# A change to a kernel

A Trainium2 kernel in raw Bass. Each change is traced through the code before it is run; then its result is given, and at the end why.

## The inputs

From the reference program:

~~~python
D_MODEL = 1024
BATCH = 1
SEQ = 1024
DEPTH = 1
DEC_BATCH = 8
DEC_SEQ = 1
PAST_LEN = 1024
PAGE_SIZE = 128
HEAD_DIM = 64
MIX_W = D_MODEL
RET_W = MIX_W // 2
ATT_W = MIX_W - RET_W
H_RET = RET_W // HEAD_DIM
H_ATT = ATT_W // HEAD_DIM
PROJ_SPLITS = [RET_W, 2 * RET_W, 3 * RET_W, 4 * RET_W, 4 * RET_W + ATT_W, 4 * RET_W + 2 * ATT_W]
N_PROJ = 4 * RET_W + 3 * ATT_W
RET_CHUNK = 128
DIL_BRANCHES = ((128, 1), (512, 4), (2048, 16))
MAX_WINDOW = 2048
N_KEYS = 128
N_EXPERTS = N_KEYS * N_KEYS
PEER_HEADS = 8
PEER_QDIM = 128
PEER_HALF = PEER_QDIM // 2
PEER_TOPK = 16
PEER_BLOCK = 128
EPS = 1e-6
F32 = jnp.float32
kernel_name = "hymba_retention_dilated_peer_step"
_drawn_inputs = setup_inputs
def setup_inputs(seed: int = 0) -> dict:
    key = jax.random.key(seed)
    ks = jax.random.split(key, 20)
    win = min(MAX_WINDOW, PAST_LEN)
    def nrm(k, shape, s):
        return jax.random.normal(k, shape, F32) * s
    return {
        "x_prompt": nrm(ks[0], (BATCH, SEQ, D_MODEL), 1.0),
        "x_sample": nrm(ks[1], (DEC_BATCH, DEC_SEQ, D_MODEL), 1.0),
        "c_prompt": nrm(ks[2], (BATCH, D_MODEL), 1.0),
        "c_sample": nrm(ks[3], (DEC_BATCH, D_MODEL), 1.0),
        "state_ret": nrm(ks[4], (DEPTH, DEC_BATCH, H_RET, HEAD_DIM, HEAD_DIM), 0.5),
        "cache_win_k": nrm(ks[5], (DEPTH, DEC_BATCH, win, H_ATT, HEAD_DIM), 1.0),
        "cache_win_v": nrm(ks[6], (DEPTH, DEC_BATCH, win, H_ATT, HEAD_DIM), 1.0),
        "w_ada": nrm(ks[7], (DEPTH, D_MODEL, 6 * D_MODEL), 0.5 * D_MODEL ** -0.5),
        "b_ada": nrm(ks[8], (DEPTH, 6 * D_MODEL), 0.02),
        "g_norm1": 1.0 + nrm(ks[9], (DEPTH, D_MODEL), 0.02),
        "w_in": nrm(ks[10], (DEPTH, D_MODEL, N_PROJ), D_MODEL ** -0.5),
        "g_qn": 1.0 + nrm(ks[11], (DEPTH, H_ATT, HEAD_DIM), 0.02),
        "g_kn": 1.0 + nrm(ks[12], (DEPTH, H_ATT, HEAD_DIM), 0.02),
        "g_ret": 1.0 + nrm(ks[13], (DEPTH, H_RET, HEAD_DIM), 0.02),
        "w_out": nrm(ks[14], (DEPTH, MIX_W, D_MODEL), MIX_W ** -0.5),
        "g_norm2": 1.0 + nrm(ks[15], (DEPTH, D_MODEL), 0.02),
        "w_pq": nrm(ks[16], (DEPTH, D_MODEL, PEER_HEADS * PEER_QDIM), D_MODEL ** -0.5),
        "sub_keys": nrm(ks[17], (DEPTH, PEER_HEADS, 2, N_KEYS, PEER_HALF), PEER_HALF ** -0.5),
        "peer_u": nrm(ks[18], (DEPTH, N_EXPERTS, D_MODEL), D_MODEL ** -0.5),
        "peer_v": nrm(ks[19], (DEPTH, N_EXPERTS, D_MODEL), PEER_HEADS ** -0.5),
    }
def setup_inputs(seed=0):
    import zlib
    import numpy as np
    out = dict(_drawn_inputs(seed))
    spreads = {}
    factors = {'g_norm1': 2.92, 'g_qn': 24.403, 'g_kn': 8.238, 'g_ret': 8.0, 'g_norm2': 22.192}
    for name, (base, spread) in spreads.items():
        noise = np.random.default_rng([zlib.crc32(name.encode()), seed]).standard_normal(out[name].shape)
        drawn = base * np.exp(spread * noise) if base else spread * noise
        out[name] = __import__('jax').numpy.asarray(drawn.astype(out[name].dtype))
    for name, factor in factors.items():
        out[name] = (out[name] * factor).astype(out[name].dtype)
    return out
~~~

## The kernel

This version passes the check below. Parts that the changes do not touch are left out, as marked.

~~~python
from contextlib import ExitStack
import numpy as np
import concourse.bass as bass
from concourse import mybir
F32 = mybir.dt.float32
U32 = mybir.dt.uint32
ALU = mybir.AluOpType
ACT = mybir.ActivationFunctionType
AX = mybir.AxisListType.X
ds = bass.ds
P = 128
D = 1024
KT = D // P
T = 1024 // P
B = 8
NC9 = B + 1
H = 8
HD = 64
HW = H * HD
G = H // 2
VA = HD + 1
SPAN = 2 * 1024 - P
NPROJ = 7
CHUNKS = NPROJ + 2
WBUF = 3
NB = 4
CK = 2
ORDER = (4, 5, 0, 1, 2, 3, 6)
EPS = 1e-6
MASKED = -1e30
LOWEST = -3e38
HP = 8
# ... lines 33 to 39 stand in the diff
NSEL = 256
ADA_COLS = 512
ADA_CHUNKS = 6 * D // ADA_COLS
def halves(keys):
    return [slice(0, 512), slice(512, keys)] if keys > 512 else [slice(0, keys)]
def build(nc, a):
    with ExitStack() as whole:
        def sem(name):
            return whole.enter_context(nc.semaphore(name))
        psA = whole.enter_context(nc.psum_tensor("pairA", [P, 1024], F32))
        psS = whole.enter_context(nc.psum_tensor("pairS", [P, 1024], F32))
        psT = whole.enter_context(nc.psum_tensor("pairT", [P, 1024], F32))
        psO = [whole.enter_context(nc.psum_tensor(f"bank{6 + i}", [P, 512], F32)) for i in range(2)]
        def keep(name, shape, dt=F32):
            return whole.enter_context(nc.sbuf_tensor("sb_" + name, shape, dt))
        ident = keep("ident", [P, P])
        tabs = keep("tabs", [P, 6, KT, NC9])
        subk = keep("subk", [P, HP, 2 * NK])
        sc_s = keep("sc_s", [HP * B, 2 * NK])
        w = [keep(f"w{i}", [P, CK, 512]) for i in range(NB)]
        x = keep("x", [P, D])
        s_w = [sem(f"weights{i}") for i in range(NB)]
        s_x = sem("x_loaded")
        early = (w, s_w, x, s_x)
        with ExitStack() as before:
            wd = [before.enter_context(nc.sbuf_tensor(f"sb_wd{i}", [P, KT, 512], F32)) for i in range(WBUF)]
            xs = before.enter_context(nc.sbuf_tensor("sb_xs", [B, D], F32))
# ... lines 67 to 69 left out
            condition(nc, a, sem, psT, psO, ident, tabs, subk, sample)
            decode(nc, a, sem, psA, psS, psT, psO, ident, tabs, subk, sc_s, sample, early)
        layer(nc, a, sem, psA, psS, psT, psO, ident, tabs, subk, sc_s, early)
def condition(nc, a, sem, psT, psO, ident, tabs, subk, sample):
    ps = [psT[:, 0:512], psT[:, 512:1024]]
    with ExitStack() as ctx:
        def sb(name, shape, dt=F32):
            return ctx.enter_context(nc.sbuf_tensor("ad_" + name, shape, dt))
# ... lines 78 to 98 left out
        def _(sp):
            sp.dma_start(cT[:], a["cT"]).then_inc(s_c, 16)
            sp.dma_start(ident[:], a["c_ident"]).then_inc(s_ident, 16)
# ... lines 102 to 124 left out
        def _(pe):
            def turn_ada(c):
                pe.wait_ge(s_arow, c + 1)
                for m in range(4):
                    col = (c * 4 + m) * NC9
                    last = pe.transpose(psO[1][:, col:col + NC9], arow[c % 2][0:NC9, m * P:(m + 1) * P],
                                        ident[0:NC9, 0:NC9])
# ... lines 132 to 146 left out
        def _(dve):
            steps = [0]
            def step(ins):
                steps[0] += 1
                ins.then_inc(s_chain, 1)
                dve.wait_ge(s_chain, steps[0])
# ... lines 153 to 157 left out
            for n, (sc, sh, gt) in enumerate(((1, 0, 2), (4, 3, 5))):
                gb = gnT[:, n, :].unsqueeze(2).to_broadcast([P, KT, NC9])
                step(dve.scalar_tensor_tensor(out=tabs[:, 3 * n, :, :], in0=sec[sc], scalar=1.0, in1=gb,
# ... lines 161 to 164 left out
def decode(nc, a, sem, psA, psT2, psT, psO, ident, tabs, subk, sc_s, sample, early):
    psS = [psA, psT2]
    ps = [psT[:, 0:512], psT[:, 512:1024]]
    BH = B * H
# ... lines 169 to 172 left out
    with ExitStack() as ctx:
        def sb(name, shape, dt=F32):
            return ctx.enter_context(nc.sbuf_tensor("de_" + name, shape, dt))
        w, s_w, xs, s_xs = sample
        xns = sb("xns", [B, D])
        h2s = sb("h2s", [B, D])
        junk = h2s
        rows = sb("rows", [NC9, 3, D])
        gts = sb("gts", [B, D])
# ... lines 182 to 185 left out
        mixs = sb("mixs", [B, D])
# ... lines 187 to 205 left out
        part = sb("part", [BH, HD])
        srg = sb("srg", [BH, HD])
        mix = sb("mix", [BH, 2, HD])
        S = sb("S", [BH, NSEL + 1])
# ... lines 210 to 287 left out
        def _(pool):
# ... lines 289 to 307 left out
            pool.dma_start(a["h2"][0:3, :].rearrange("(o r) n -> o r n", o=1), rows[B:NC9, :, :]).then_inc(s_st, 16)
            pool.wait_ge(s_h2, 2)
            pool.dma_start(a["x_mid"][T * P:T * P + B, :], xms[:]).then_inc(s_st, 16)
            pool.dma_start(a["h2"][T * P:T * P + B, :], h2s[:]).then_inc(s_st, 16)
# ... lines 312 to 356 left out
        def _(pe):
            pe.wait_ge(s_xn, 1)
            for k in range(KT):
                last = pe.transpose(psO[0][:, k * B:(k + 1) * B], xns[:, k * P:(k + 1) * P], ident[0:B, 0:B])
# ... lines 361 to 370 left out
            for n, sec_no in enumerate((2, 3, 4, 5)):
                if n >= 2:
                    pe.wait_ge(s_rowc, n - 1)
                for k in range(KT):
                    last = pe.transpose(psS[n % 2][0:NC9, k * P:(k + 1) * P], tabs[:, sec_no, k, :], ident[:])
                last.then_inc(s_rows, 1)
            pe.wait_ge(s_aq, 1)
            pe.transpose(psO[0][:, 0:BH], aq2[:].rearrange("p e d -> p (e d)"), ident[0:BH, 0:BH]).then_inc(s_aT, 1)
# ... lines 379 to 388 left out
            for j in range(2):
                last = pe.transpose(psO[0][:, j * BH:(j + 1) * BH], S[:, j * P:(j + 1) * P], ident[0:BH, 0:BH])
# ... lines 391 to 401 left out
            for k in range(KT):
                last = pe.transpose(psO[1][:, k * B:(k + 1) * B], mixs[:, k * P:(k + 1) * P], ident[0:B, 0:B])
# ... lines 404 to 414 left out
            for k in range(KT):
                last = pe.transpose(psO[1][:, k * B:(k + 1) * B], h2s[:, k * P:(k + 1) * P], ident[0:B, 0:B])
            last.then_inc(s_sp, 1)
            pe.wait_ge(s_sa, 1)
            for half in range(2):
                c = CHUNKS + half
                pe.wait_ge(s_w[c % WBUF], 16 * (c // WBUF + 1))
                for k in range(KT):
                    last = pe.matmul(psS[1][0:B, half * 512:half * 512 + 512], h2sT[:, k, :], w[c % WBUF][:, k, :],
# ... lines 424 to 426 left out
            for h in range(HP):
                last = pe.transpose(psO[1][:, h * B:(h + 1) * B], q_s[:, h * P:(h + 1) * P], ident[0:B, 0:B])
# ... lines 429 to 435 left out
        def _(dve):
            steps = [0]
            def step(ins):
                steps[0] += 1
                ins.then_inc(s_ch, 1)
                dve.wait_ge(s_ch, steps[0])
            def norm(src, n):
                step(dve.tensor_tensor_reduce(junk[:], src[:], src[:], 1.0, 0.0, ALU.mult, ALU.add, stB[:, 0:1]))
                dve.tensor_scalar(stB[:, 1:2], stB[:, 0:1], 1.0 / D, EPS, ALU.mult, ALU.add).then_inc(s_var, 1)
# ... lines 445 to 519 left out
def layer(nc, a, sem, psA, psS, psT, psO, ident, tabs, subk, sc_s, early):
    GROUPS = TOPK // GRP
    STEPS = HP * GROUPS
    N = T * HP
# ... lines 524 to 562 left out
    with ExitStack() as ctx:
        def sb(name, shape, dt=F32):
            return ctx.enter_context(nc.sbuf_tensor("pr_" + name, shape, dt))
# ... lines 566 to 570 left out
        h2b = kTva[:, 0:B * D].rearrange("p (b d) -> p b d", b=B)
        dist = sb("dist", [P, 1024])
        count = sb("count", [P, 1024])
        mask = sb("mask", [P, P])
        gk = sb("gk", [P, HW])
        wend = sb("wend", [P, H])
        qst = sb("qst", [P, H])
        cdecay = sb("cdecay", [P, G])
        qkscale = sb("qkscale", [P, 2 * H])
        gqT = sb("gqT", [P, G])
        gretT = sb("gretT", [P, KT])
        hT = sb("hT", [P, KT, P])
        qk = sb("qk", [P, 2 * HW])
        rows4 = sb("rows4", [P, 4, HW])
        gt1row = rows4[:, 0:2, :].rearrange("p a c -> p (a c)")
        b2row = rows4[:, 2:4, :].rearrange("p a c -> p (a c)")
        turned = sb("turned", [P, 3, G, P])
        rqT, kwT, aqT = (turned[:, i] for i in range(3))
        mixT = turned[:, 0:2].rearrange("p a g i -> p (a g) i")
        state = sb("state", [P, G, P])
        sp = [sb(f"sp{i}", [P, 1024]) for i in range(2)]
        pt = sb("pt", [P, 1024])
        st = sb("st", [P, 64])
        ss, var, std, rstd = (st[:, i:i + 1] for i in range(4))
        ssx, varx, stdx, rstdx = ([st[:, 4 + 4 * u + i:5 + 4 * u + i] for u in range(2)] for i in range(4))
        nmax = st[:, 16:24]
        rden = st[:, 24:32]
        mu = st[:, 32:40]
# ... lines 599 to 605 stand in the diff
        sc = sb("sc", [P, 2 * NK])
        work = sb("work", [P, 256])
        cand = sb("cand", [P, TOPK, TOPK])
        hit = cand
        top = sb("top", [P, 3, TOPK])
        pos = sb("pos", [P, 3, TOPK], U32)
        half_pos = sb("half_pos", [P, 2, TOPK], U32)
        half_f = sb("half_f", [P, 2, TOPK])
# ... lines 614 to 620 stand in the diff
        dot = sb("dot", [P, TOPK])
        act_h = sb("act_h", [P, TOPK])
        expert_s = sb("expert_s", [ROWS_S, TOPK])
        delta_s = sb("delta_s", [ROWS_S, TOPK])
# ... lines 625 to 633 stand in the diff
        hTB = sp[0][:].rearrange("p (k i) -> p k i", k=KT)
        def x_of(t):
            return pt if t in SECOND else x
        def hT_of(t):
            return hTB if t in SECOND else hT[:]
        def qk_of(t):
            return raw[:, 0:2, :].rearrange("p a c -> p (a c)") if t in SECOND else qk[:]
        def rows_of(t):
            return raw[:, 2:6, :] if t in SECOND else rows4[:]
        s_const = sem("layer_const_loaded")
        s_init = sem("layer_buffers_set")
        s_rows = sem("rows_loaded")
        s_varx = sem("x_variance")
        s_stdx = sem("x_deviation")
        s_var = sem("variance")
        s_std = sem("deviation")
        s_xT = sem("x_turned")
        s_xTA = sem("x_turned_read")
        s_wu = sem("weights_used")
        s_pjB = sem("second_projected")
        s_evB = sem("second_projection_read")
        s_av = sem("values_staged")
        s_rk = sem("second_retention_rows_weighed")
        s_xn = sem("x_normed")
        s_T = sem("turned_in_psum")
        s_TA = sem("turned_read_act")
        s_TD = sem("turned_read_dve")
        s_pj = sem("projected")
        s_evA = sem("projection_read_act")
        s_evD = sem("projection_read_dve")
        s_qkn = sem("qk_normed")
        s_rs = sem("ret_scores")
        s_sT = sem("ret_scores_masked")
        s_state = sem("ret_state")
        s_S = sem("att_scores")
        s_nm = sem("att_max")
        s_P = sem("att_probs")
        s_PT = sem("att_probs_weighted")
        s_pv = sem("att_output")
        s_gated = sem("ret_gated")
        s_mix = sem("mixed")
        s_xm = sem("x_mid_chunk")
        s_h2 = sem("h2_ready")
        s_q = sem("queries_copied")
        s_owk = sem("stored_wk")
        s_owv = sem("stored_wv")
        s_oxm = sem("stored_x_mid")
        s_oret = sem("stored_state")
        s_ch = sem("dve_step")
        s_sc = sem("peer_scores")
# ... lines 684 to 690 stand in the diff
        s_gelu = sem("gelu")
        s_coef = sem("expert_weights")
        s_dg = sem("values_weighted")
        s_free = sem("ring_free")
        s_y = sem("peer_summed")
        s_yT = sem("peer_sum_copied")
        s_yb = sem("peer_sum_turned_back")
        s_out = sem("y_ready")
        s_xmid = sem("x_mid_loaded")
        s_st = sem("y_stored")
        s_tops = sem("sample_experts_chosen")
        s_ges = sem("sample_gates_exp")
        s_gts = sem("sample_gates")
        s_xs = sem("sample_experts_stored")
        s_xl = sem("sample_experts_loaded")
        s_sxT = sem("sample_experts_placed")
        s_ws = sem("sample_inputs_loaded")
        s_h2b = sem("sample_h2_spread")
        s_dgs = sem("sample_weights_placed")
        s_ysum = sem("sample_summed")
        s_ys = sem("y_sample_stored")
        w_in = a["w_in"].rearrange("(k p) n -> p k n", p=P)
        w_out = a["w_out"].rearrange("(k p) n -> p k n", p=P)
        w_pq = a["w_pq"].rearrange("(k p) n -> p k n", p=P)
        consts = [(wend, a["c_wend"]), (cdecay, a["c_cdecay"]), (qkscale, a["c_qkscale"]), (iota, a["c_iota"]),
                  (gk, a["g_qk"][:, HW:2 * HW]), (mask, a["c_intra"][:, 0:P]),
                  (dist, a["c_dist"][:, 0:1024]), (count, a["c_count"][:, 0:1024])]
# ... lines 718 to 723 left out
        def _(spq):
# ... lines 725 to 743 left out
            def load_rows(t):
                if own(t):
                    spq.wait_ge(s_gated, t + 1)
                    spq.dma_start(gt1row, a["h2"][0:1, :].to_broadcast([P, D])).then_inc(s_rows, 16)
                    spq.dma_start(b2row, a["h2"][2:3, :].to_broadcast([P, D])).then_inc(s_rows, 16)
                spq.wait_ge(s_pv, t * H + H)
                spq.dma_start(sp[0][:], a["x_all"][t * P:(t + 1) * P, :]).then_inc(s_rows, 16)
                spq.dma_start(pt[:], a["h2"][1:2, :].to_broadcast([P, D])).then_inc(s_rows, 16)
# ... lines 752 to 806 left out
            ret = a["ret_prompt"].rearrange("(g e d) f -> e d g f", e=2, d=HD)
            for e in range(2):
                spq.dma_start(ret[e], state[e * HD:(e + 1) * HD, :, e * HD:(e + 1) * HD]).then_inc(s_oret, 16)
            store_y(T - 2)
            load_mid(T - 1)
            spq.wait_ge(s_q, 2 * T)
            spq.wait_ge(s_TA, 5 * T)
            spq.wait_ge(s_owv, 16 * T)
            spq.dma_start(gt2s, a["gt2_sample"]).then_inc(s_ws, 16)
            spq.dma_start(xmid_s, a["x_mid"][T * P:T * P + B, :]).then_inc(s_ws, 16)
            for b in range(B):
                row = a["h2"][T * P + b:T * P + b + 1, :].to_broadcast([P, D])
                spq.dma_start(h2b[:, b, :], row).then_inc(s_h2b, 16)
            for n, (src, name) in enumerate(((expert_s, "expert_s"), (gate_s, "gate_s"))):
                spq.wait_ge(s_gts, n + 1)
                spq.dma_start(a[name].rearrange("h b k -> (h b) k"), src[:]).then_inc(s_xs, 16)
            spq.wait_ge(s_xs, 32)
            for dst, name in ((expT_f, "expert_s"), (gateT, "gate_s")):
                for h in range(HP):
                    spq.dma_start(dst[h * TOPK:(h + 1) * TOPK, :], a[name][h].rearrange("b k -> k b"),
                                  allow_slow_non_contiguous=True).then_inc(s_xl, 16)
            store_y(T - 1)
            spq.wait_ge(s_out, T + 1)
            spq.dma_start(a["y_sample"], y_s).then_inc(s_ys, 16)
            spq.wait_ge(s_owk, 16 * T)
            spq.wait_ge(s_oret, 32)
            spq.wait_ge(s_ys, 16)
# ... lines 834 to 857 stand in the diff
                for t in range(T):
                    if own(t):
                        tiles = (t, t + 1) if t in FIRST else (t,)
                        yield when(t, 0)
                        for v in tiles:
                            act.wait_ge(s_varx, v + 1)
                            act.activation(stdx[v - t], varx[v - t], ACT.Sqrt).then_inc(s_stdx, 1)
                        for v in tiles:
                            yield when(t, 3 + 2 * (v - t))
                            act.wait_ge(s_xT, v + 1)
                            for k in range(KT):
                                last = act.activation(hT_of(v)[:, k, :], psT[:, k * P:(k + 1) * P], ACT.Identity,
                                                      scale=tabs[:, 0, k, B:B + 1], bias=tabs[:, 1, k, B:B + 1])
                            last.then_inc(s_xTA, 1)
                    def queries(t):
                        act.wait_ge(s_T, 14 * t + 14)
                        act.activation(qT[:].rearrange("p h i -> p (h i)"), psT[:], ACT.Copy).then_inc(s_TA, 1)
                    def second(i):
                        if t in FIRST:
                            p = FIRST[t]
                            act.wait_ge(s_pjB, NPROJ * p + i + 1)
                            if i == 1:
                                act.wait_ge(s_owk, 16 * t)
                            if i < 6:
                                act.activation(raw[:, i, :], psO[1][:], ACT.Silu if i == 5 else ACT.Copy).then_inc(s_evB, 1)
                            else:
                                act.activation(staged[:, 1, :], psO[1][:], ACT.Copy).then_inc(s_av, 1)
                                act.activation(va[:, t + 1, :].rearrange("p (h e) -> p h e", e=VA)[:, :, 0:HD],
                                               psO[1][:].rearrange("p (h d) -> p h d", d=HD), ACT.Copy).then_inc(s_evB, 1)
                    def turned_aqk():
# ... lines 888 to 891 left out
                        for g in range(G):
                            act.activation(aqT[:, g, :], psT[:, g * P:(g + 1) * P], ACT.Identity, scale=gqT[:, g:g + 1])
# ... lines 894 to 954 left out
                    for k in range(KT):
                        last = act.activation(mixT[:, k, :], psT[:, k * P:(k + 1) * P], ACT.Identity,
# ... lines 957 to 972 left out
            def scores_out(n):
                act.wait_ge(s_sc, n + 1)
                if n >= 1:
                    act.wait_ge(s_scu, n)
                act.activation(sc[:], psO[0][:, 0:2 * NK], ACT.Copy).then_inc(s_scc, 1)
            pace = Pace(front())
            pace.upto(-1)
            def gates(n):
                act.wait_ge(s_top, n + 1)
                act.activation(gate_h[n % 2][:], delta[n % 2][:], ACT.Exp,
                               accum_out=gsum[n % 2][:, 0:1]).then_inc(s_ge, 1)
            for n in range(AHEAD):
                scores_out(n)
                if n == 1:
                    gates(0)
            for n in range(N):
                u = n % 2
                act.wait_ge(s_gn, n + 1)
                for q in range(GROUPS):
                    j = n * GROUPS + q
                    act.wait_ge(s_dot, j + 1)
                    c = slice(q * GRP, q * GRP + GRP)
                    act.activation(act_h[:, c], dot[:, c], ACT.Gelu).then_inc(s_gelu, 1)
                    act.wait_ge(s_gelu, j + 1)
                    for s in range(q * GRP, q * GRP + GRP):
                        last = act.activation(act_h[:, s:s + 1], act_h[:, s:s + 1], ACT.Identity, scale=gate_h[u][:, s:s + 1])
# ... lines 999 to 1005 stand in the diff
                        gates(n + 1)
                    if q == 2 and n == N - 1:
                        act.wait_ge(s_tops, 1)
                        act.activation(gate_s[:], delta_s[:], ACT.Exp, accum_out=gsum_s[:, 0:1]).then_inc(s_ges, 1)
                    if q == 7 and n + AHEAD < N:
                        scores_out(n + AHEAD)
                    pace.upto(j)
            for b in range(B):
                act.wait_ge(s_dot, N * GROUPS + b + 1)
                act.activation(act_h[:, b:b + 1], dot[:, b:b + 1], ACT.Gelu).then_inc(s_gelu, 1)
        @block.tensor
        def _(pe):
            def product(t, n, q, lhs, out):
                i = CHUNK0[t] + 4 * n + q
                pe.wait_ge(s_w[i % NB], 16 * (i // NB + 1))
                for j in range(CK):
                    k = q * CK + j
                    last = pe.matmul(out, lhs[:, k, :], w[i % NB][:, j, :], start=(k == 0), stop=(k == KT - 1))
                return last
            def alone(t, n, q, lhs, bank):
                last = product(t, n, q, lhs, psS[:, bank * 512:bank * 512 + 512])
                last.then_inc(s_wu, 1)
                if q == 3:
                    pe.wait_ge(s_wu, CHUNK0[t] + 4 * n + 4)
                    pe.sem_inc(s_pj, 1)
            def across(t, m, k, lhs):
# ... lines 1032 to 1041 left out
            def turn(src, at, n):
                for k in range(n):
                    last = pe.transpose(psT[:, at + k * P:at + (k + 1) * P], src[:, k * P:(k + 1) * P], ident[:])
                return last
            def front():
                for t in range(T):
# ... lines 1048 to 1184 left out
                    turn(h2[t % 2], 0, KT).then_inc(s_T, 1)
                    for k in range(KT):
                        yield mark(t, 34 + k // 2)
                        if k == 0:
                            pe.wait_ge(s_TA, 5 * t + 4)
                            pe.wait_ge(s_xm, 2 * t + 2)
                        across(t, 1, k, hT)
                    if t not in SECOND or t == T - 1:
                        yield mark_queries(t)
                        turn_queries(t)
            def peer_scores(n):
                pe.wait_ge(s_TA, 5 * (n // HP) + 5)
                if n >= 1:
                    pe.wait_ge(s_scc, n)
                pe.matmul(psO[0][:, 0:2 * NK], qT[:, n % HP, :], subk[:, n % HP, :],
                          start=True, stop=True).then_inc(s_sc, 1)
            pace = Pace(front())
            pace.upto(-1)
            for n in range(AHEAD):
                peer_scores(n)
            for n in range(N):
                t, h = n // HP, n % HP
                for q in range(GROUPS):
                    if q == 0 and h == 0 and t >= 1:
                        pe.wait_ge(s_yT, t)
                        for k in range(KT):
                            last = pe.transpose(psA[:, k * P:(k + 1) * P], yT[:, k, :], ident[:])
                        last.then_inc(s_yb, 1)
                        pe.wait_ge(s_out, t)
                    pe.wait_ge(s_dg, n * GROUPS + q + 1)
# ... lines 1215 to 1221 stand in the diff
                    if q == 5 and n + AHEAD < N:
                        peer_scores(n + AHEAD)
                    pace.upto(n * GROUPS + q)
            pe.wait_ge(s_yT, T)
            for k in range(KT):
# ... lines 1227 to 1236 stand in the diff
        def _(dve):
            steps = [0]
            def step(ins):
                steps[0] += 1
                ins.then_inc(s_ch, 1)
                dve.wait_ge(s_ch, steps[0])
            def restart():
                dve.sem_clear(s_ch)
                steps[0] = 0
            def heads(ap):
                return ap.rearrange("p (h d) -> p h d", d=HD)
            def front():
                for t in range(T):
                    keys = keys_of(t)
                    rows = rows_of(t)
                    rqw, kw, srg = rows[:, 0, :], rows[:, 1, :], rows[:, 3, :]
                    osb = rqw
                    qkt = qk_of(t)
                    def squares_qk():
                        step(dve.tensor_tensor(pt[:], qkt, qkt, ALU.mult))
                        step(dve.tensor_reduce(ssq, heads(pt[:]), AX, ALU.add))
                        dve.tensor_scalar(varq, ssq, 1.0 / HD, EPS, ALU.mult, ALU.add).then_inc(s_var, 1)
                    def weigh_rows(dst, src, by):
                        return dve.tensor_tensor(heads(dst), heads(src), by[:].unsqueeze(2).to_broadcast([P, H, HD]), ALU.mult)
                    def norm_qk():
                        dve.wait_ge(s_std, 3 * t + 1)
                        step(dve.reciprocal(rstdq, stdq))
# ... lines 1264 to 1266 left out
                        dve.tensor_tensor(qkt[:, HW:2 * HW], qkt[:, HW:2 * HW], gk[:], ALU.mult).then_inc(s_qkn, 1)
                    if own(t):
                        tiles = (t, t + 1) if t in FIRST else (t,)
                        yield when(t, 0)
                        for v in tiles:
# ... lines 1272 to 1274 left out
                            dve.tensor_scalar(varx[v - t], ssx[v - t], 1.0 / D, EPS, ALU.mult, ALU.add).then_inc(s_varx, 1)
# ... lines 1276 to 1407 left out
                    dve.tensor_scalar(var, ss, 1.0 / D, EPS, ALU.mult, ALU.add).then_inc(s_var, 1)
# ... lines 1409 to 1411 left out
                    step(dve.scalar_tensor_tensor(out=h2[t % 2][:], in0=qk[:], scalar=rstd, in1=pt[:],
                                                  op0=ALU.mult, op1=ALU.mult))
                    dve.tensor_tensor(h2[t % 2][:], h2[t % 2][:], b2row, ALU.add).then_inc(s_h2, 1)
# ... lines 1415 to 1421 left out
            def choose(part, r, scores, delta, expert_f):
                if part in (1, 2):
                    c = part - 1
                    best8(r, top[0:r, c, :], pos[0:r, c, :], scores[:, c * NK:(c + 1) * NK], NK)
                    next8(r, top[0:r, c, :], pos[0:r, c, :], NK)
                if part == 3:
                    step(dve.tensor_tensor(cand[0:r], top[0:r, 0, :].unsqueeze(2).to_broadcast([r, TOPK, TOPK]),
                                           top[0:r, 1, :].unsqueeze(1).to_broadcast([r, TOPK, TOPK]), ALU.add))
                    best8(r, top[0:r, 2, :], pos[0:r, 2, :], cand[0:r].rearrange("p a b -> p (a b)"), TOPK * TOPK)
                if part == 4:
                    next8(r, top[0:r, 2, :], pos[0:r, 2, :], TOPK * TOPK)
                    step(dve.tensor_scalar(half_pos[0:r, 0, :], pos[0:r, 2, :], 4, None, ALU.logical_shift_right))
                    step(dve.tensor_scalar(half_pos[0:r, 1, :], pos[0:r, 2, :], TOPK - 1, None, ALU.bitwise_and))
                    step(dve.tensor_copy(half_f[0:r], half_pos[0:r]))
                    step(dve.tensor_copy(key_f[0:r], pos[0:r, 0:2, :]))
                if part in (5, 6):
                    c = part - 5
                    step(dve.tensor_tensor(hit[0:r], half_f[0:r, c, :].unsqueeze(2).to_broadcast([r, TOPK, TOPK]),
                                           iota[0:r].unsqueeze(1).to_broadcast([r, TOPK, TOPK]), ALU.is_equal))
                    step(dve.tensor_tensor(hit[0:r], hit[0:r],
                                           key_f[0:r, c, :].unsqueeze(1).to_broadcast([r, TOPK, TOPK]), ALU.mult))
                    step(dve.tensor_reduce(pick[0:r, c, :], hit[0:r], AX, ALU.add))
                if part == 7:
                    step(dve.tensor_scalar(delta[:], top[0:r, 2, :], top[0:r, 2, 0:1], None, ALU.subtract))
                    step(dve.scalar_tensor_tensor(out=expert_f[:], in0=pick[0:r, 0, :], scalar=float(NK),
                                                  in1=pick[0:r, 1, :], op0=ALU.mult, op1=ALU.add))
            def choose_next(part, n):
                u = n % 2
                if part == 1:
                    dve.wait_ge(s_scc, n + 1)
                choose(part, P, sc, delta[u], expert_f)
# ... lines 1453 to 1459 stand in the diff
                step(dve.reciprocal(gsum[u][:, 1:2], gsum[u][:, 0:1]))
                dve.tensor_scalar(gate_h[u][:], gate_h[u][:], gsum[u][:, 1:2], None, ALU.mult).then_inc(s_gn, 1)
            PARTS = 8
# ... lines 1463 to 1469 stand in the diff
                if n == 0:
                    gates(0)
            for n in range(N):
                t, h, u = n // HP, n % HP, n % 2
# ... lines 1474 to 1482 stand in the diff
                        dve.wait_ge(s_free, n * TOPK)
                        if t + 1 < T and own(t + 1):
                            dve.wait_ge(s_T, 14 * (t + 1) + 1)
                            dve.wait_ge(s_owk, 16 * (t + 2))
                        else:
                            dve.wait_ge(s_oxm, 16 * (t + 1))
                        dve.tensor_tensor(yT, psA[:].rearrange("p (k i) -> p k i", k=KT),
                                          tabs[:, 5, :, B:B + 1].to_broadcast([P, KT, P]), ALU.mult).then_inc(s_yT, 1)
                    if n + 2 < N:
                        choose_next(q, n + 2)
                    if q == 0 and h == 0 and t >= 1:
                        dve.wait_ge(s_xmid, 16 * t)
                        dve.wait_ge(s_yb, t)
# ... lines 1496 to 1501 stand in the diff
                            dve.sem_inc(s_tops, 1)
                            dve.sem_inc(s_gts, 1)
                    if n == N - 1 and q == 4:
                        dve.wait_ge(s_ges, 1)
                        step(dve.reciprocal(gsum_s[:, 1:2], gsum_s[:, 0:1]))
                        dve.tensor_scalar(gate_s[:], gate_s[:], gsum_s[:, 1:2], None, ALU.mult).then_inc(s_gts, 1)
                    pace.upto(n * GROUPS + q)
            restart()
            dve.wait_ge(s_free, N * TOPK)
            dve.tensor_tensor(yT, psA[:].rearrange("p (k i) -> p k i", k=KT),
                              tabs[:, 5, :, B:B + 1].to_broadcast([P, KT, P]), ALU.mult).then_inc(s_yT, 1)
            dve.wait_ge(s_xmid, 16 * T)
            dve.wait_ge(s_yb, T)
# ... lines 1515 to 1524 stand in the diff
                if b >= 1:
                    c = b - 1
                    dve.wait_ge(s_gelu, N * GROUPS + c + 1)
                    dve.tensor_scalar(coef[:, c, c:c + 1], act_h[:, c:c + 1], gateT[:, c:c + 1], None, ALU.mult)\
                       .then_inc(s_dgs, 1)
            dve.wait_ge(s_ws, 32)
            dve.wait_ge(s_ysum, 1)
            step(dve.tensor_tensor(y_s, psS[0:B, :], gt2s, ALU.mult))
            dve.tensor_tensor(y_s, y_s, xmid_s, ALU.add).then_inc(s_out, 1)
def _constants():
    f = np.float64
    c = {"c_ident": np.eye(P)}
    c["c_iota"] = np.tile(np.arange(TOPK, dtype=f), (P, 1))
    def counts(d):
        inside = [(d >= 0) & (d <= window) & (d % dil == 0) for window, dil in BRANCHES]
        return np.sum(inside, axis=0).astype(f)
    p, col = np.arange(P)[:, None], np.arange(SPAN)[None, :]
    d = p + (T - 1) * P - col
    c["c_dist"] = np.where(counts(d) > 0, -d, MASKED)
    d = (T - 1 - col // P) * P + col % P - p
    c["c_count"] = counts(d)
    log_decay = np.log1p(-np.exp2(-5.0 - np.arange(H, dtype=f)))
    i = np.arange(P)
    diff = i[None, :] - i[:, None]
    c["c_intra"] = np.concatenate([np.where(diff >= 0, np.exp(np.maximum(diff, 0) * g), 0) * HD ** -0.5
                                   for g in np.concatenate([log_decay[0::2], log_decay[1::2]])], axis=1)
    pair = np.exp((i + 1)[None, None, :] * log_decay.reshape(G, 2, 1))
    c["c_wstart"] = np.repeat(pair.transpose(1, 0, 2), HD, axis=0).reshape(P, G * P)
    c["c_wend"] = np.exp((P - 1 - i)[:, None] * log_decay[None, :]) * HD ** -0.5
    c["c_cdecay"] = np.repeat(np.exp(P * log_decay).reshape(G, 2).T, HD, axis=0)
# ... lines 1555 to 1566 left out
def _layout(x):
    z = {k: np.asarray(v) for k, v in x.items()}
    r = {"x_sample": z["x_sample"][:, 0]}
    r["x_all"] = np.concatenate([z["x_prompt"][0], np.zeros((P, D), np.float32)])
    c = np.concatenate([z["c_sample"], z["c_prompt"]], axis=0).T
# ... lines 1572 to 1575 left out
    r["gnT"] = np.stack([z["g_norm1"][0].reshape(KT, P).T, z["g_norm2"][0].reshape(KT, P).T], axis=1)
# ... lines 1577 to 1581 left out
    r["uv"] = np.concatenate([z["peer_u"][0], z["peer_v"][0]], axis=1)
# ... lines 1583 to 1588 left out
    r["g_qk_s"] = np.tile(np.stack([z["g_qn"][0], z["g_kn"][0]], axis=1), (B, 1, 1))
# ... lines 1590 to 1592 left out
_OUTS = {"y_prompt": (1024, D), "y_sample": (B, D), "ret_prompt": (H * HD, HD), "wk_prompt": (1024, HW),
         "wv_prompt": (1024, HW), "ret_sample": (B * H, HD * HD), "wk_sample": (B * H, HD), "wv_sample": (B * H, HD)}
_SCRATCH = {"x_mid": ((T + 1) * P, D), "h2": ((T + 1) * P, D), "gt2_sample": (B, D),
            "expert_s": (HP, B, TOPK), "gate_s": (HP, B, TOPK), "proj_s": (NPROJ, B, HW), "mix_s": (B * H, 2 * HD)}
def kernel(**inputs):
# ... lines 1598 to 1611 left out
    return (got["y_prompt"].reshape(1, 1024, D), got["y_sample"].reshape(B, 1, D),
# ... lines 1613 to 1615 left out
~~~

## The check

Each version is built for the chip and then run in the instruction-level simulator with its race detector on. The run must end, and the outputs must be finite and agree with the reference within bounds. A version can fail by a data race, a semaphore race, a deadlock, NaN or inf, wrong values, a read of memory that it has not written, or a refusal by the build. The simulator fills memory that was never written with NaN and refuses most reads of bytes that still belong to an earlier tile.

## Change 1, to the kernel above

~~~diff
--- before.py
+++ after.py
@@ -33,7 +33,8 @@
 TOPK = 16
 NK = 128
 SLOTS = HP * TOPK
-RING = 8
+RING_U = 6
+RING_V = 10
 GRP = 2
 PAST = 1024
 BRANCHES = ((128, 1), (512, 4), (2048, 16))
@@ -599,7 +600,8 @@
         st16 = sb("st16", [P, 4, 16])
         ssq, varq, stdq, rstdq = (st16[:, i, :] for i in range(4))
         iota = sb("iota", [P, TOPK])
-        ring = [sb(f"ring{i}", [P, 2 * D]) for i in range(RING)]
+        ring_u = [sb(f"ring_u{i}", [P, D]) for i in range(RING_U)]
+        ring_v = [sb(f"ring_v{i}", [P, D]) for i in range(RING_V)]
         h2 = [sb(f"h2_{i}", [P, D]) for i in range(2)]
         xmid = sb("xmid", [P, D])
         qT = sb("qT", [P, HP, P])
@@ -614,7 +616,8 @@
         key_f = sb("key_f", [P, 2, TOPK])
         pick = sb("pick", [P, 2, TOPK])
         expert_f = sb("expert_f", [P, TOPK])
-        expert = [sb(f"expert{u}", [P, TOPK], U32) for u in range(2)]
+        expert_u = [sb(f"expert_u{u}", [P, TOPK], U32) for u in range(2)]
+        expert_v = [sb(f"expert_v{u}", [P, TOPK], U32) for u in range(2)]
         delta = [sb(f"delta{u}", [P, TOPK]) for u in range(2)]
         gate_h = [sb(f"gate_h{u}", [P, TOPK]) for u in range(2)]
         gsum = [sb(f"gsum{u}", [P, 2]) for u in range(2)]
@@ -625,9 +628,10 @@
         gate_s = sb("gate_s", [ROWS_S, TOPK])
         gsum_s = sb("gsum_s", [ROWS_S, 2])
         expT_f = sb("expT_f", [P, B])
-        expT = sb("expT", [P, B], U32)
+        expT_u = sb("expT_u", [P, B], U32)
+        expT_v = sb("expT_v", [P, B], U32)
         gateT = sb("gateT", [P, B])
-        coef = sb("coef", [P, B, B])
+        coef = gk[:, 0:B * B].rearrange("p (b c) -> p b c", b=B)
         gt2s, xmid_s, y_s = x[0:B, :], sp[0][0:B, :], sp[1][0:B, :]
         yT = qk[:].rearrange("p (k i) -> p k i", k=KT)
         staged = sp[1][:].rearrange("p (u c) -> p u c", u=2)
@@ -684,7 +688,8 @@
         s_scc = sem("peer_scores_copied")
         s_scu = sem("peer_scores_used")
         s_top = sem("experts_chosen")
-        s_g = [sem(f"gathered{i}") for i in range(RING)]
+        s_gu = [sem(f"gathered_u{i}") for i in range(RING_U)]
+        s_gv = [sem(f"gathered_v{i}") for i in range(RING_V)]
         s_ge = sem("gates_exp")
         s_gn = sem("gates_normalised")
         s_dot = sem("dots")
@@ -834,24 +839,38 @@
             spq.wait_ge(s_st, 16 * T)
         @block.gpsimd
         def _(pool):
-            def gather(r, index):
-                pool.indirect_dma_start(ring[r][:], None, a["uv"],
-                                        bass.IndirectOffsetOnAxis(ap=index, axis=0)).then_inc(s_g[r], 16)
+            rows_uv = a["uv"].rearrange("e (c d) -> (e c) d", c=2)
+            def gather_u(i, index):
+                pool.indirect_dma_start(ring_u[i % RING_U][:], None, rows_uv,
+                                        bass.IndirectOffsetOnAxis(ap=index, axis=0)).then_inc(s_gu[i % RING_U], 16)
+            def gather_v(i, index):
+                pool.indirect_dma_start(ring_v[i % RING_V][:], None, rows_uv,
+                                        bass.IndirectOffsetOnAxis(ap=index, axis=0)).then_inc(s_gv[i % RING_V], 16)
             pool.memset(va, 1.0).then_inc(s_init, 1)
             pool.memset(state[:], 0.0).then_inc(s_init, 1)
             pool.memset(gretT[:], 1.0).then_inc(s_init, 1)
+            def dots_before(i):
+                return (i // GRP + 1) if i < N * TOPK else N * GROUPS + (i - N * TOPK) + 1
             for n in range(N):
                 pool.wait_ge(s_top, n + 1)
                 for s in range(TOPK):
-                    if n * TOPK + s >= RING:
-                        pool.wait_ge(s_free, n * TOPK + s - RING + 1)
-                    gather(s % RING, expert[n % 2][:, s:s + 1])
+                    i = n * TOPK + s
+                    if i >= RING_U:
+                        pool.wait_ge(s_dot, dots_before(i - RING_U))
+                    gather_u(i, expert_u[n % 2][:, s:s + 1])
+                    if i >= RING_V:
+                        pool.wait_ge(s_free, i - RING_V + 1)
+                    gather_v(i, expert_v[n % 2][:, s:s + 1])
             pool.wait_ge(s_xl, 32 * HP)
-            pool.tensor_copy(expT[:], expT_f[:]).then_inc(s_sxT, 1)
-            pool.wait_ge(s_sxT, 1)
+            pool.tensor_scalar(expT_u[:], expT_f[:], 2.0, None, ALU.mult).then_inc(s_sxT, 1)
+            pool.tensor_scalar(expT_v[:], expT_f[:], 2.0, 1.0, ALU.mult, ALU.add).then_inc(s_sxT, 1)
+            pool.wait_ge(s_sxT, 2)
             for b in range(B):
-                pool.wait_ge(s_free, N * TOPK - RING + b + 1)
-                gather(b, expT[:, b:b + 1])
+                i = N * TOPK + b
+                pool.wait_ge(s_dot, dots_before(i - RING_U))
+                gather_u(i, expT_u[:, b:b + 1])
+                pool.wait_ge(s_free, i - RING_V + 1)
+                gather_v(i, expT_v[:, b:b + 1])
         @block.scalar
         def _(act):
             def front():
@@ -999,7 +1018,9 @@
                     last.then_inc(s_coef, 1)
                     act.wait_ge(s_coef, j + 1)
                     for s in range(q * GRP, q * GRP + GRP):
-                        last = act.activation(ring[s % RING][:, D:2 * D], ring[s % RING][:, D:2 * D], ACT.Identity,
+                        i = n * TOPK + s
+                        act.wait_ge(s_gv[i % RING_V], 16 * (i // RING_V + 1))
+                        last = act.activation(ring_v[i % RING_V][:], ring_v[i % RING_V][:], ACT.Identity,
                                               scale=act_h[:, s:s + 1])
                     last.then_inc(s_dg, 1)
                     if q == 2 and n + 1 < N:
@@ -1215,7 +1236,7 @@
                     for s in range(q * GRP, q * GRP + GRP):
                         for k in range(KT):
                             last = pe.matmul(psA[:, k * P:(k + 1) * P],
-                                             ring[s % RING][:, D + k * P:D + (k + 1) * P], ident[:],
+                                             ring_v[(n * TOPK + s) % RING_V][:, k * P:(k + 1) * P], ident[:],
                                              start=(h == 0 and s == 0 and k % 4 == 0), stop=False, is_transpose=True,
                                              skip_group_check=True)
                         last.then_inc(s_free, 1)
@@ -1227,10 +1248,12 @@
                 last = pe.transpose(psA[:, k * P:(k + 1) * P], yT[:, k, :], ident[:])
             last.then_inc(s_yb, 1)
             for b in range(B):
+                i = N * TOPK + b
                 pe.wait_ge(s_dgs, b + 1)
+                pe.wait_ge(s_gv[i % RING_V], 16 * (i // RING_V + 1))
                 for half in range(2):
                     last = pe.matmul(psS[0:B, half * 512:half * 512 + 512], coef[:, b, :],
-                                     ring[b][:, D + half * 512:D + half * 512 + 512],
+                                     ring_v[i % RING_V][:, half * 512:half * 512 + 512],
                                      start=(b == 0), stop=(b == B - 1), skip_group_check=True)
             last.then_inc(s_ysum, 1)
         @block.vector
@@ -1453,7 +1476,10 @@
                 if part == 2:
                     dve.sem_inc(s_scu, 1)
                 if part == 7:
-                    dve.tensor_copy(expert[u][:], expert_f[:]).then_inc(s_top, 1)
+                    step(dve.tensor_scalar(pick[:, 0, :], expert_f[:], 2.0, None, ALU.mult))
+                    step(dve.tensor_scalar(pick[:, 1, :], expert_f[:], 2.0, 1.0, ALU.mult, ALU.add))
+                    step(dve.tensor_copy(expert_u[u][:], pick[:, 0, :]))
+                    dve.tensor_copy(expert_v[u][:], pick[:, 1, :]).then_inc(s_top, 1)
             def gates(n):
                 u = n % 2
                 dve.wait_ge(s_ge, n + 1)
@@ -1463,7 +1489,6 @@
             assert PARTS == GROUPS
             pace = Pace(front())
             pace.upto(-1)
-            step(dve.memset(coef[:], 0.0))
             for n in range(2):
                 for part in range(PARTS):
                     choose_next(part, n)
@@ -1474,9 +1499,10 @@
                 restart()
                 for q in range(GROUPS):
                     for s in range(q * GRP, q * GRP + GRP):
-                        r = s % RING
-                        dve.wait_ge(s_g[r], (n * (TOPK // RING) + s // RING) * 16 + 16)
-                        last = dve.tensor_tensor_reduce(ring[r][:, 0:D], ring[r][:, 0:D], h2[t % 2][:], 1.0, 0.0,
+                        i = n * TOPK + s
+                        r = i % RING_U
+                        dve.wait_ge(s_gu[r], 16 * (i // RING_U + 1))
+                        last = dve.tensor_tensor_reduce(ring_u[r][:], ring_u[r][:], h2[t % 2][:], 1.0, 0.0,
                                                         ALU.mult, ALU.add, dot[:, s:s + 1])
                     last.then_inc(s_dot, 1)
                     if q == 0 and h == 0 and t >= 1:
@@ -1496,6 +1522,8 @@
                         dve.tensor_tensor(xmid[:], psA[:], xmid[:], ALU.add).then_inc(s_out, 1)
                     if q == 4 and n + 1 < N:
                         gates(n + 1)
+                    if n == N - 2 and q == 0:
+                        step(dve.memset(coef, 0.0))
                     if n == N - 2:
                         choose(q, ROWS_S, sc_s, delta_s, expert_s)
                         if q == GROUPS - 1:
@@ -1515,10 +1543,12 @@
             dve.tensor_tensor(xmid[:], psA[:], xmid[:], ALU.add).then_inc(s_out, 1)
             for b in range(B + 1):
                 if b < B:
-                    dve.wait_ge(s_g[b], N * (TOPK // RING) * 16 + 16)
+                    i = N * TOPK + b
+                    r = i % RING_U
+                    dve.wait_ge(s_gu[r], 16 * (i // RING_U + 1))
                     if b == 0:
                         dve.wait_ge(s_h2b, 16 * B)
-                    dve.tensor_tensor_reduce(ring[b][:, 0:D], ring[b][:, 0:D], h2b[:, b, :], 1.0, 0.0,
+                    dve.tensor_tensor_reduce(ring_u[r][:], ring_u[r][:], h2b[:, b, :], 1.0, 0.0,
                                              ALU.mult, ALU.add, dot[:, b:b + 1]).then_inc(s_dot, 1)
                 if b == 0:
                     dve.wait_ge(s_xl, 32 * HP)
~~~

### Trace

1. Hunks in order.
- Constants: `RING = 8` becomes `RING_U = 6`, `RING_V = 10`.
- Ring buffers: eight [P, 2048] tiles become six `ring_u` and ten `ring_v` tiles of [P, 1024].
- Indices: `expert` becomes `expert_u` and `expert_v`, two U32 tiles each.
- Sample: `expT` becomes `expT_u` and `expT_v`; `coef` becomes a view of `gk[:, 0:64]`.
- Semaphores: `s_g[8]` becomes `s_gu[6]` and `s_gv[10]`.
- Pool: each slot makes two gathers with different gates; the sample indices come from two `tensor_scalar` instructions.
- ACT: waits `s_gv` before scaling `ring_v`.
- PE: reads `ring_v`; the sample part waits `s_gv`.
- DVE choice: part 7 makes 2e and 2e+1 in `pick`, then copies them to both index tiles.
- DVE: the early `coef` memset goes; dots use `ring_u` and `s_gu`; the memset returns at n = N-2, q = 0; the sample dots use `ring_u`.

2. Space and view. The rings held 8 x 8192 = 65536 bytes per partition; they now hold 16 x 4096 = 65536. The index tiles add 128 + 32 bytes and `coef` gives back 256. `a["uv"]` has u then v in each row, so `"e (c d) -> (e c) d"` puts u of expert e in row 2e and v in row 2e+1. That agrees with the factors 2.0 and 1.0, and the largest row, 32767, is exact in fp32.

3. Do the u slots recycle safely? For i = 6 the pool waits `s_dot` >= (0)//2+1 = 1, the pair of slots 0 and 1. For i = 7 it is again 1. For i = 21 (n = 1, s = 5) it is 15//2+1 = 8, the pair 14 and 15. DVE waits `16 * (i // RING_U + 1)`: i = 6 asks 32 on `s_gu[0]`, after two gathers. The second gather was issued only after the dot that waited for the first, so one DMA is in flight per semaphore. The last prompt slot, 1023, is in r = 3 with 16*171. Counts agree.

4. Do the v slots recycle safely? For i = 10 the pool waits `s_free` >= 1, which PE increments after slot 0. PE followed `s_dg`, which followed ACT's `s_gv[0]` >= 16. For i = 1023 the gate is 1014. ACT now waits for v itself, so the lost wait on the joint row is replaced, and PE's transposes inherit it through `s_dg`.

5. Can the shared pool queue lock up? u(i+1) stands behind v(i), which needs slot i-10 freed. Slot i-10 needs its dot, ACT's scaling and PE, all from gathers earlier in the queue. At a tile boundary, DVE does the dot of q = 0, needing u(16n+1), behind v(16n), which waits `s_free` >= 16n-9. PE blocks on `s_yT` only after finishing slot 16n-1, so those frees come. Nothing closes a cycle in the printed lines.

6. Who may overwrite the indices? DVE at iteration n, q = 7 runs `choose_next(q, n + 2)`; part 7 writes `expert_u[u]` and `expert_v[u]` with u = (n+2) % 2 = n % 2. Those are the tiles that the gathers of head n read. Before the change, one gather read one index tile, and DVE had waited for all sixteen gathers through `s_g` before that write.

For `expert_u` this still holds: the dots of q = 7 waited for `s_gu` of slot 16n+15, and each earlier dot waited for its own slot.

For `expert_v` the question is which DVE wait covers `gather_v(i, expert_v[n % 2][:, s:s + 1])` with s = 15. The queue order is u(16n+15), then `pool.wait_ge(s_free, i - RING_V + 1)`, then v(16n+15). Completion of u(16n+15) says nothing about a later instruction.

7. Follow n = 0. At q = 7 DVE has waited u(15). v(15) needs `s_free` >= 6, so PE must finish slot 5. DVE never waits on `s_gv`. One indirect edge is `gates(1)` at q = 4, which waits `s_ge`; ACT issues that exponent at its q = 2, after `s_gv` for slots 0 to 5. That orders only the reads of columns 0 to 5. The wait `s_scc` in part 1 at q = 1 cannot come from ACT's q = 7 of the same head, which still needs later dots.

After the q = 7 dots, the printed path to the write holds only `step` waits on DVE's own `s_ch`. The `s_free` wait belongs to the `q == 0 and h == 0` tile boundary work. Hidden `front()` waits run in `pace.upto` and cannot fall between the last dot and this write.

8. Could a wait taken before that dot stand in? ACT reaches `s_gv` of slot 15 only after `act.wait_ge(s_dot, j + 1)` for q = 7, which DVE raises just before the choice, so no earlier DVE wait can carry ACT's knowledge of v(15). Pool itself signals nothing to DVE after issuing v(15). The read of `expert_v[0][:, 15:16]` and the copy `dve.tensor_copy(expert_v[u][:], pick[:, 1, :])` are therefore unordered. The Trainium skill's DMA page gives the full completion semaphore as the only order a kernel author has. In time the two are also close: v(15) may still be waiting or reading its indices when u(15) has landed. If the write comes first, slot 15 takes another head's v row. This repeats for every n with n + 2 < N.

9. The `coef` view. `gk` is loaded as a constant and read by `norm_qk` on DVE. The memset at n = N-2, q = 0 lies in the last tile's expert work, after that tile's front produced its h2, with DVE's `step` waits between that read and the memset. The diagonal writes come after it with `step` between, and PE reads after `s_dgs`. This one is sound.

10. Sample tail. b = 0 waits `dots_before(1018)` = 510; b = 6 gives N*GROUPS + 1 = 513, the first sample dot. The v gates end at 1022, below 1024. The two pool `tensor_scalar` instructions write separate tiles, both counted by `s_sxT` >= 2, and read SBUF only. PE's `s_gv` wait covers v, which the u-only dot no longer vouches for. In part 7, `pick` is overwritten only after the stepped `expert_f` instruction has read it.

11. Weighing. Slot counts, views, space and aliasing hold. The fault is the missing order between head n's late v gathers reading `expert_v[n % 2]` and DVE rewriting that tile for head n+2. It exists on every schedule as an unordered pair and is first met at n = 0, q = 7; wrong values would be only its possible consequence. The forecast is that the race detector reports a data race.

Verdict before the run: it fails with a data race (chance of passing: 14 in 100).

### Result

The version failed with a data race.

~~~text
RaceCondition: Single-core race (core 0)
WRITE(pr_expert_v0) without proper synchronization with prior op READ(pr_expert_v0) that updates gathered_v5 to 32, but this WRITE only waited on gathered_v5 >= 16.
Prior Instruction I-1666 :  PL DMACopy out=[dt.float32@pr_ring_v5_set:[[1024, 128], [1, 1024]]] in=[dt.float32@uv_set:[[1024, 32768], [1, 1024]], dt.uint32@pr_expert_v0_set+15:[[16, 128], [1, 1]], R[Pool_last_index_1664]] queue=qPoolDynamic mode=Copy oob_is_err=True cce_op=AluOpType.bypass single_packet=False ant_dge_precooked=False  update:S[gathered_v5]+=16
Current Instruction I-28212 : DVE TensorCopy wait:S[dve_step]>=39 out=[dt.uint32@pr_expert_v0_set:[[16, 128], [1, 16]]] in=[dt.float32@pr_pick_set+16:[[32, 128], [1, 16]]]  update:S[experts_chosen]++1
~~~

## Trying a fix

Steps 6 to 8 of the trace found this fault. Slot 15 of head 0 is v ring 5, second use, hence `gathered_v5` to 32 in I-1666; I-28212 carries only slot 5's 16. The repair must make DVE wait for each v gather before rewriting its index tile.

~~~diff
--- before.py
+++ after.py
@@ -1480,4 +1480,7 @@
                     step(dve.tensor_scalar(pick[:, 1, :], expert_f[:], 2.0, 1.0, ALU.mult, ALU.add))
                     step(dve.tensor_copy(expert_u[u][:], pick[:, 0, :]))
+                    if n >= 2:
+                        for i in range((n - 1) * TOPK - RING_V, (n - 1) * TOPK):
+                            dve.wait_ge(s_gv[i % RING_V], 16 * (i // RING_V + 1))
                     dve.tensor_copy(expert_v[u][:], pick[:, 1, :]).then_inc(s_top, 1)
             def gates(n):
~~~

For n = 2 the waits cover slots 6 to 15; slots 0 to 5 precede slots 10 to 15 through ACT, PE and `s_free`. A refill's increment follows the counted one by the same chain, so no semaphore race follows. Slot 15 needs PE to finish slot 5, in the pair that u(15) already required through v(14), so no new deadlock is expected. No space is added. A second fault behind left-out lines is the remaining risk. Chance of passing: 82 in 100.

The patched version passed the check.

The pass confirms that the ten `s_gv` waits close the race in the simulator, with no deadlock or semaphore race; the patched version was not run on a chip. The patch cures the fault: completion of the gathers is the order that the rewrite needs. It gives up an overlap, since DVE now stands at part 7 until head n-2's last v rows have landed.

## Why change 1 failed

The rule that decides the case is in the Trainium skill's DMA page: the ordering available to a kernel author is a DMA's completion semaphore. Once a gather's full count has arrived, its read of its indices is over; here the only count taken close to the write was that of a sibling gather issued earlier, which shows nothing about the later one.

In the kernel before the change one gather fetched u and v, so DVE's `s_g` waits covered all sixteen index reads. By the code a chip is likely exposed too, since nothing in the failing version keeps the write behind the late gather, which could then fetch wrong rows (inferred, not run).

The trace in hindsight. Steps 6 to 8 decided it and hold: they named the tile, the slot, the head and an indirect edge through `gates(1)`. Recounted: `dots_before(15)` = 8, slot 1023 in r = 3 with 16*171, v gate 1014, sample gates 510 and 513, last v gate 1022, rings 65536 bytes. Step 9 takes the end of the last tile's reads of `gk` partly from left-out `front()` lines and the pace. The failure settles the `expert_v` doubt; the patched version's pass bears out in the simulator the slot recycling, the `coef` view and the sample tail, which the patch leaves unchanged.

To carry over. When one gather is split into two that complete on different semaphores, check each index tile's next writer against the completion of the gather that reads it; a wait on a sibling gather issued before it does not cover it.
